# A change to a kernel

A Trainium2 kernel in Tile for eight cores. Each change is traced through the code before it is run; then its result is given, and at the end why.

## The inputs

From the reference program:

~~~python
D_MODEL = 1024
BATCH = 1
SEQ = 512
DEPTH = 2
N_MIXERS = 2
N_A_LAYERS = (DEPTH + N_MIXERS - 1) // N_MIXERS
N_B_LAYERS = DEPTH // N_MIXERS
A_HEADS = D_MODEL // 128
A_DHEAD = D_MODEL // (2 * A_HEADS)
A_VDIM = 2 * A_DHEAD
Q_BLOCK = 128
R_HEADS = max(4, D_MODEL // 256)
R_DK = D_MODEL // R_HEADS
R_DV = 2 * R_DK
CHUNK = 128
D_FF = 4 * D_MODEL
PLE_DIM = 256
EPS = 1e-6
kernel_name = "hybrid_diffattn_retnet_sqrelu_ple"
_drawn_inputs = setup_float32
def setup_float32(seed: int = 0) -> dict:
    key = jax.random.key(0)
    ks = jax.random.split(key, 24)
    f32 = jnp.float32
    def nrm(k, shape, scale):
        return jax.random.normal(k, shape, f32) * scale
    def gain(k, shape):
        return 1.0 + 0.02 * jax.random.normal(k, shape, f32)
    return {
        "x": nrm(ks[0], (BATCH, SEQ, D_MODEL), 1.0),
        "p": nrm(ks[1], (DEPTH, BATCH, SEQ, PLE_DIM), 1.0),
        "norm_mix": gain(ks[2], (DEPTH, D_MODEL)),
        "norm_mlp": gain(ks[3], (DEPTH, D_MODEL)),
        "norm_pe": gain(ks[4], (DEPTH, D_MODEL)),
        "a_w_qkv": nrm(ks[5], (N_A_LAYERS, D_MODEL, 3 * D_MODEL), D_MODEL ** -0.5),
        "a_w_o": nrm(ks[6], (N_A_LAYERS, A_HEADS * A_VDIM, D_MODEL), (A_HEADS * A_VDIM) ** -0.5),
        "a_g_q": gain(ks[7], (N_A_LAYERS, A_DHEAD)),
        "a_g_k": gain(ks[8], (N_A_LAYERS, A_DHEAD)),
        "a_lam_q1": nrm(ks[9], (N_A_LAYERS, A_DHEAD), 0.1),
        "a_lam_k1": nrm(ks[10], (N_A_LAYERS, A_DHEAD), 0.1),
        "a_lam_q2": nrm(ks[11], (N_A_LAYERS, A_DHEAD), 0.1),
        "a_lam_k2": nrm(ks[12], (N_A_LAYERS, A_DHEAD), 0.1),
        "a_g_sub": gain(ks[13], (N_A_LAYERS, A_VDIM)),
        "r_w_in": nrm(ks[14], (N_B_LAYERS, D_MODEL, 2 * R_HEADS * R_DK + 2 * R_HEADS * R_DV), D_MODEL ** -0.5),
        "r_w_out": nrm(ks[15], (N_B_LAYERS, R_HEADS * R_DV, D_MODEL), (R_HEADS * R_DV) ** -0.5),
        "r_g_gn": gain(ks[16], (N_B_LAYERS, R_DV)),
        "mlp_w1": nrm(ks[17], (DEPTH, D_MODEL, D_FF), D_MODEL ** -0.5),
        "mlp_w2": nrm(ks[18], (DEPTH, D_FF, D_MODEL), 0.5 * D_FF ** -0.5),
        "pe_w_up": nrm(ks[19], (DEPTH, PLE_DIM, D_MODEL), PLE_DIM ** -0.5),
        "pe_w_gate": nrm(ks[20], (DEPTH, D_MODEL, D_MODEL), D_MODEL ** -0.5),
    }
def setup_float32(seed=0):
    import zlib
    import numpy as np
    out = dict(_drawn_inputs(seed))
    spreads = {}
    factors = {'norm_mlp': 4.381,
     'norm_pe': 64.0,
     'a_g_q': 3.969,
     'a_g_k': 4.388,
     'a_lam_q1': 4.81,
     'a_lam_k1': 8.0,
     'a_g_sub': 3.858,
     'r_g_gn': 58.29,
     'a_lam_q2': 8.0,
     'a_lam_k2': 8.0}
    for name, (base, spread) in spreads.items():
        noise = np.random.default_rng([zlib.crc32(name.encode()), seed]).standard_normal(out[name].shape)
        drawn = base * np.exp(spread * noise) if base else spread * noise
        out[name] = __import__('jax').numpy.asarray(drawn.astype(out[name].dtype))
    for name, factor in factors.items():
        out[name] = (out[name] * factor).astype(out[name].dtype)
    return out
def setup_inputs():
    return {k: jnp.asarray(v).astype(jnp.bfloat16) for k, v in setup_float32(0).items()}
~~~

## The kernel

This version passes the check below. Parts that the changes do not touch are left out, as marked.

~~~python
import math
from contextlib import ExitStack
import concourse.bass as bass
from concourse import mybir
from concourse.masks import make_identity
AF = mybir.ActivationFunctionType
OP = mybir.AluOpType
BF = mybir.dt.bfloat16
F32 = mybir.dt.float32
F32R = mybir.dt.float32r
ALL = [list(range(8))]
EPS = 1e-6
# ... lines 13 to 18 left out
def kernel(tc, ins, outs):
# ... lines 20 to 29 left out
    ):
        def bank(dtype=F32, shape=(128, 512)):
            return pp.tile(list(shape), dtype, name="bk", tag="bk", bufs=7)
# ... lines 33 to 35 left out
        hp_ = ph.enter_context(tc.sbuf_pool(name="ph1", bufs=1))
        sp_pid = nc.sync.partition_id()
# ... lines 38 to 40 left out
        def wload(dst, src, after=None):
            d = nc.sync.dma_start(out=dst, in_=src)
            if after is not None:
                tc.add_manual_dep(d.ins, after.ins.name, SYNC, reason="weights load window")
# ... lines 45 to 48 left out
        scr = wp.tile([128, 8, 1024], BF, name="scr", tag="big", bufs=4)
        xt = [scr[:, t, :] for t in range(4)]
# ... lines 51 to 56 left out
        ident = cp.tile([128, 128], BF, name="ident")
# ... lines 58 to 78 left out
        hT = wp.tile([128, 8, 512], F32R, name="hT", tag="big", bufs=4)
        def rows(ap):
            return ap.rearrange("(k p) c -> p k c", p=128)
        def load_big(dst, src, nk, after=None):
            for k in range(0, nk, 2):
                wload(dst[:, k:k + 2, :], src[:, k:k + 2, :], after)
        def new_big(name):
            return wp.tile([128, 8, 1024], BF, name=name, tag="big", bufs=4)
        w1, w2, wg, wu = [None] * 2, [None] * 2, [None] * 2, [None] * 2
        def load_w1(i, after=None):
            w1[i] = wp.tile([128, 8, 512], BF, name=f"w1_{i}", tag="w1")
            load_big(w1[i], rows(ins["mlp_w1"][i]), 8, after)
        def load_w2(i, after=None):
            w2[i] = wp.tile([128, 4, 1024], BF, name=f"w2_{i}", tag="w2")
            load_big(w2[i], rows(ins["mlp_w2"][i]), 4, after)
        def load_wu(i, after=None):
            wu[i] = wp.tile([128, 2, 1024], BF, name=f"wu_{i}", tag="wu")
            load_big(wu[i], rows(ins["pe_w_up"][i]), 2, after)
        isrc = rows(ins["r_w_in"][0])
        osrc = rows(ins["r_w_out"][0])
        wo = new_big("wo")
        load_big(wo, rows(ins["a_w_o"][0]), 8)
        load_w1(0)
# ... lines 102 to 108 stand in the diff
        ones2 = cp.tile([128, 128], BF, name="ones2")
        nc.vector.memset(ones2[:], 0.0)
        nc.vector.memset(ones2[0:64, 0:64], 1.0)
        nc.vector.memset(ones2[64:128, 64:128], 1.0)
        zeros = cp.tile([128, 128], BF, name="zeros")
        nc.vector.memset(zeros[:], 0.0)
        onesr = cp.tile([1, 128], F32R, name="onesr")
        nc.vector.tensor_copy(onesr[:], ones[0:1, :])
        one11 = cp.tile([1, 1], F32, name="one11")
        nc.vector.memset(one11[:], 1.0)
        eps_t = cp.tile([128, 1], F32, name="eps_t")
        nc.vector.memset(eps_t[:], EPS)
        one_t = cp.tile([128, 1], F32, name="one_t")
# ... lines 122 to 142 stand in the diff
        xall = [[t[:, h] for h in range(4)] for t in xfull]
        xall.append(xall[0])
        oT = mp.tile([128, 512], BF, name="oT")
        oall = mp.tile([128, 8, 64], BF, name="oall")
        PIECES = [(0, 2), (2, 2), (4, 2), (6, 1), (7, 1)]
        part = [mp.tile([128, n, 512], BF, name=f"part{q}") for q, (_, n) in enumerate(PIECES)]
        rsb = [mp.tile([128, 8, n, 64], BF, name=f"rsb{q}") for q, (_, n) in enumerate(PIECES)]
# ... lines 150 to 156 left out
        shared = [t[:] for t in xfull] + [oall[:]] + [t[:] for t in rsb]
        shared += [rs_all[:], ssall[:], zall[0][:], zall[1][:]]
        nsem = 32
        with tc.collective(replica_groups=ALL, shared_outs=shared, sems=nsem) as cc:
# ... lines 161 to 166 left out
                s = free.pop()
                inc = cc.remote_dma_broadcast_einops(dst, src, remote_sem=s, rearrange=pat)
                cc.wait_inc(s, inc, acquire=[dst])
            def warm_pe(n):
                b = bank(F32, (128, 4, 128))
# ... lines 172 to 191 stand in the diff
            nc.vector.tensor_copy(gv0[:], gps[:])
            gmix = lambda i: gv0[:, i * 8:i * 8 + 8]
            gv = cp.tile([128, 64], F32, name="gv")
            gmlp = lambda i: gv[:, 16 + i * 8:24 + i * 8]
            gpe = lambda i: gv[:, 32 + i * 8:40 + i * 8]
            wf = [hp_.tile([128, 8, 128], F32R, name=f"wf{j}") for j in range(3)]
            def fold_qkv(j):
                nc.vector.tensor_tensor(out=wf[j][:], in0=wqkv[j],
                                        in1=gmix(0).unsqueeze(2).to_broadcast([128, 8, 128]), op=OP.mult)
            lprod = cp.tile([128, 2, 64], F32, name="lprod")
            lam4v = lam4[:].rearrange("p (a b) d -> p a b d", b=2)
            lsum = cp.tile([128, 2], F32, name="lsum")
            lexp = cp.tile([128, 2], F32, name="lexp")
            nlam = cp.tile([128, 1], F32, name="nlam")
            xln = kp.tile([128, 4], F32, name="xln")
            xrs = kp.tile([128, 4], F32, name="xrs")
            xms = kp.tile([128, 4], F32, name="xms")
            dms = hp_.tile([128, 4, 128], BF, name="dms")
            nc.scalar.activation(out=xln[:], in_=xss[:], func=AF.Ln, scale=1.0 / 1024, bias=eps_t[:, 0:1])
            nc.scalar.activation(out=xms[:], in_=xln[:], func=AF.Exp)
# ... lines 212 to 217 stand in the diff
            gsub = cp.tile([128, 1], F32, name="gsub")
            gq = cp.tile([128, 1], F32, name="gq")
            gk = gv[:, 50:51]
            def load_pT():
                pts = []
                for i in range(2):
                    pps = bank(BF, (128, 2, 64))
                    for k in range(2):
                        nc.tensor.transpose(pps[:, k, :], po[i][:, k * 128:(k + 1) * 128], ident[0:64, 0:64])
                    t = kp.tile([128, 2, 64], BF, name=f"pT{i}")
                    nc.vector.tensor_copy(t[:], pps[:])
                    pts.append(t)
                return pts
            def times_gain(res, g, name, sl=slice(0, 8)):
                t = kp.tile([128, 8, 64], F32, name=name, tag="xg", bufs=2)
                n = sl.stop - sl.start
                nc.gpsimd.tensor_tensor(out=t[:, sl, :], in0=res[:, sl, :],
                                        in1=g[:, sl].unsqueeze(2).to_broadcast([128, n, 64]), op=OP.mult)
                return t
            qps, sqs = [], []
            for j in range(2):
                ps = bank()
                for k in range(8):
                    nc.tensor.matmul(ps[:], wf[j][:, k, :], hT[:, k, :], start=k == 0, stop=k == 7)
                qps.append(ps)
                sq = sp.tile([128, 512], BF, name="sq")
                nc.scalar.activation(out=sq[:], in_=ps[:], func=AF.Square)
                sqs.append(sq)
            vps = bank(BF, (128, 64))
            nc.tensor.transpose(vps[:], vrow[:], ident[0:64, 0:64])
# ... lines 248 to 272 stand in the diff
            nc.vector.tensor_copy(lg[:], lgs[:, bass.ds(dve_pid, 1)])
            jrow = cp.tile([1, 896], F32R, name="jrow")
            for o, j in ((0, 256), (256, 384), (384, 0)):
                nc.vector.tensor_scalar(out=jrow[:, o:o + 512 - j], in0=io[:, j:512], scalar1=slope[0:1, 0:1], scalar2=None,
# ... lines 277 to 284 stand in the diff
            def v_transpose():
                vp = bank(F32, (128, 4, 128))
                for t in range(4):
                    nc.tensor.matmul(vp[:, t, :], vt[:, t * 128:(t + 1) * 128], identr[:], start=True, stop=True)
                return vp
            aT = hp_.tile([128, 4, 512], BF, name="aT")
            xres = kp.tile([128, 8, 64], F32, name="xres0", tag="xres", bufs=2)
            nc.vector.tensor_copy(xres[:], hT[:, :, bass.ds(dve_pid * 64, 64)])
            xg = times_gain(xres, gmlp(0), "xg0")
            nc.vector.scalar_tensor_tensor(out=nlam[:], in0=lexp[:, 1:2], scalar=-0.2, in1=lexp[:, 0:1],
                                           op0=OP.add, op1=OP.subtract)
            nms = hp_.tile([128, 8], F32, name="nms")
# ... lines 297 to 306 stand in the diff
                    o = 0
                    for qb in qbs:
# ... lines 309 to 314 stand in the diff
                    for c in range(2):
                        nc.tensor.matmul(pss[c][:, o:o + n], qk[0][c * 64:c * 64 + 64, qb * 128:(qb + 1) * 128],
                                         qk[1][c * 64:c * 64 + 64, 0:n], start=False, stop=True,
                                         skip_group_check=True)
                    o += n
                o = 0
                for qb in qbs:
                    n = (qb + 1) * 128
                    for c in range(2):
                        i = qb * 2 + c
                        nc.vector.reduce_max(nms[:, i:i + 1], pss[c][:, o:o + n], axis=mybir.AxisListType.X,
                                             negate=True)
                        e = hp_.tile([128, n], BF, name=f"e{i}")
                        nc.scalar.activation(out=e[:], in_=pss[c][:, o:o + n], func=AF.Exp, bias=nms[:, i:i + 1],
                                             accum_out=sums[:, i:i + 1])
                        es[i] = e
                    o += n
# ... lines 332 to 345 stand in the diff
                for kb in range(qb + 1):
# ... lines 347 to 357 stand in the diff
                                     aT[:, kb, qb * 128:(qb + 1) * 128], start=kb == 0, stop=kb == qb)
            def norm_o(po_, half):
                sq = sp.tile([128, 256], BF, name="sqh")
                nc.scalar.activation(out=sq[:], in_=po_[:], func=AF.Square)
                ss = bank(F32, (128, 256))
                nc.tensor.matmul(ss[:], ones[:], sq[:], start=True, stop=True)
                l = sp.tile([128, 256], F32, name="ol", bufs=1)
                nc.scalar.activation(out=l[:], in_=ss[:], func=AF.Ln, scale=1.0 / 128, bias=eps_t[:, 0:1])
                r = sp.tile([128, 256], F32, name="or_", bufs=1)
# ... lines 367 to 392 stand in the diff
            nc.gpsimd.affine_select(out=dtab[:], in_=dtab[:], pattern=[[1, 512]], compare_op=OP.is_ge,
                                    fill=0.0, base=0, channel_multiplier=-1)
            pT = load_pT()
            warm_pe(4)
            def project_out(nk, lhs, rhs, xres, xg, g, xb_t, ig, name, pre=None):
                banks = [bank(F32, (128, 2, 64)) for _ in range(4)]
                if pre is not None:
                    for q in range(4):
                        nc.tensor.matmul(banks[q][:].rearrange("p a b -> p (a b)"), zeros[:], ident[:],
                                         start=True, stop=False, skip_group_check=True)
                        for mm in range(2):
                            for j, k in enumerate(pre):
                                i = nc.tensor.matmul(banks[q][:, mm, :], lhs(k, q * 2 + mm), rhs(k),
                                                     start=False, stop=False, skip_group_check=True)
                nr = kp.tile([128, 8, 64], F32, name=name, tag="xres", bufs=2)
                ks = [k for k in range(nk) if pre is None or k not in pre]
                for q in range(4):
                    for mm in range(2):
                        m = q * 2 + mm
                        for j, k in enumerate(ks):
                            last = nc.tensor.matmul(banks[q][:, mm, :], lhs(k, m), rhs(k),
                                                    start=pre is None and j == 0, stop=j == len(ks) - 1,
                                                    skip_group_check=True)
                    for mm in range(2):
                        m = q * 2 + mm
                        nc.vector.scalar_tensor_tensor(out=xb_t[:, m, :], in0=banks[q][:, mm, :],
                                                       scalar=g[:, m:m + 1], in1=xg[:, m, :], op0=OP.mult, op1=OP.add)
                    gather(xall[ig][q], xb_t[:, 2 * q:2 * q + 2, :], "R p k t -> S p k R t")
                for q in range(4):
                    nc.vector.tensor_tensor(out=nr[:, 2 * q:2 * q + 2, :], in0=banks[q][:],
                                            in1=xres[:, 2 * q:2 * q + 2, :], op=OP.add)
                return nr, last
            def xk(i, k):
                return xall[i][k // 2][:, k % 2, :, :]
            def square(xr, sl, sq):
                nc.scalar.activation(out=sq[:, sl, :], in_=xr[:, sl, :], func=AF.Square)
            def own_logs(st, name):
                l = kp.tile([128, 64], F32, name=name, tag="ownl", bufs=2)
                nc.scalar.activation(out=l[:], in_=st[:], func=AF.Ln, scale=1.0 / 1024, bias=eps_t[:, 0:1])
                return l
            def stat_mm(st, sq, ks):
                for k in ks:
                    nc.tensor.matmul(st[:], ones[:], sq[:, k, :], start=k == 0, stop=k == 7)
            def up_proj(i, g):
                u = bank(F32, (128, 8, 64))
                for m in range(8):
                    for k in range(2):
# ... lines 440 to 446 stand in the diff
                nc.gpsimd.tensor_tensor(out=tg[:], in0=t[:], in1=g.unsqueeze(2).to_broadcast([128, 8, 64]), op=OP.mult)
                return t, tg
            def mlp_ple(i, ig, xres, gnext, xb_t, send, hook, warm):
                warm_pe(warm)
                sq = sp.tile([128, 8, 64], BF, name="sqo")
                square(xres, slice(0, 8), sq)
                hp = [bank() for _ in range(4)]
                for q in range(4):
                    for m in range(4):
                        for k in (2 * q, 2 * q + 1):
                            mm_ = nc.tensor.matmul(hp[m][:], w1[i][:, k, m * 128:(m + 1) * 128], xk(ig, k),
                                                   start=k == 0, stop=k == 7)
                    hook(q, mm_)
# ... lines 460 to 462 left out
                for m in range(4):
                    rl = hp_.tile([128, 512], F32 if m == 3 else BF, name=f"rl{m == 3}", bufs=1 if m == 3 else 2)
                    nc.scalar.activation(out=rl[:], in_=hp[m][:], func=AF.Relu)
                    h = hp_.tile([128, 512], BF, name=f"h{m}")
                    if m == 3:
                        nc.scalar.activation(out=h[:], in_=rl[:], func=AF.Square)
                    else:
                        nc.vector.scalar_tensor_tensor(out=h[:], in0=hp[m][:], scalar=0.0, in1=rl[:],
                                                       op0=OP.max, op1=OP.mult)
                    hh.append(h)
                l = own_logs(st, f"lm{i}")
                rs2 = kp.tile([128, 64], F32, name=f"rs2_{i}", tag="rs2")
                nc.scalar.activation(out=rs2[:], in_=l[:], func=AF.Exp, scale=-1.0)
# ... lines 476 to 481 stand in the diff
                def ffn_out(ms, fouter):
                    pss = [bank() for _ in ms]
                    for a, b in ([(f, j) for f in range(4) for j in range(len(ms))] if fouter else
                                 [(f, j) for j in range(len(ms)) for f in range(4)]):
                        nc.tensor.matmul(pss[b][:], w2[i][:, a, ms[b] * 128:(ms[b] + 1) * 128], hh[a][:],
                                         start=a == 0, stop=a == 3)
                    for j, m in enumerate(ms):
                        q = next(q for q, (m0, n) in enumerate(PIECES) if m0 <= m < m0 + n)
                        m0, n = PIECES[q]
                        if m % 2 == 0:
                            nc.scalar.copy(part[q][:, m - m0, :], pss[j][:])
                        else:
                            nc.vector.tensor_copy(part[q][:, m - m0, :], pss[j][:])
                        if m == m0 + n - 1:
                            scatter(rsb[q][:], part[q][:], "R p m (S t) -> S p R m t")
                sq2 = sp.tile([128, 8, 64], BF, name="sqo")
                state = {}
# ... lines 499 to 515 stand in the diff
                                                in1=gnext[:, sl].unsqueeze(2).to_broadcast([128, n, 64]), op=OP.mult)
                def gate_piece(q):
                    m0, n = PIECES[q]
                    if q == 0:
                        state["z"] = [bank(F32, (128, 4, 64)) for _ in range(2)]
                        state["st"] = stat_bank()
                        for h in range(2):
                            nc.tensor.matmul(state["z"][h][:].rearrange("p a b -> p (a b)"), zeros[:], hh[0][:, 0:256],
                                             start=True, stop=False, skip_group_check=True)
                    for m in range(8):
                        for k in range(m0, m0 + n):
                            nc.tensor.matmul(state["z"][m // 4][:, m % 4, :], wg[i][:, k, m * 128:(m + 1) * 128],
                                             nb[:, k, :], start=False, stop=k == 7, skip_group_check=True)
                    stat_mm(state["st"], sq2, range(m0, m0 + n))
                ffn_out([0, 1, 2], True)
                ffn_out([3], False)
                up, upg = up_proj(i, gnext)
# ... lines 533 to 551 stand in the diff
                base = nrg if gnext is not None else nr
                sgs = []
                def gate_fn(h):
                    sl = slice(2 * h, 2 * h + 2)
# ... lines 556 to 605 stand in the diff
            xres = mlp_ple(0, 0, xres, gmix(1), xb[1], send0, hook0, 3)
            warm_pe(8)
# ... lines 608 to 614 stand in the diff
                    for k in (2 * q, 2 * q + 1):
                        mm_ = nc.tensor.matmul(qps[c][:], win[:, k, c * 128:(c + 1) * 128], xk(1, k),
                                               start=k == 0, stop=k == 7)
                if q == 1:
                    st = stat_bank()
                    stat_mm(st, sq, range(8))
# ... lines 621 to 627 stand in the diff
            qkT = []
            for c in range(4):
                t = hp_.tile([128, 512], BF, name=f"rqk{c}")
                if c % 2:
                    nc.vector.tensor_copy(t[:], qps[c][:])
                else:
                    nc.scalar.copy(t[:], qps[c][:])
                qkT.append(t)
# ... lines 636 to 644 left out
            nc.vector.scalar_tensor_tensor(out=rcs[:], in0=rc0[:], scalar=1.0 / 16, in1=rc0[:], op0=OP.mult,
                                           op1=OP.mult)
            erl = hp_.tile([1, 512], F32, name="erl", tag="gc")
            nc.scalar.activation(out=erl[:], in_=rs_flat[0:1, :], func=AF.Ln)
# ... lines 649 to 651 left out
            def ret_gate(e):
# ... lines 653 to 661 left out
                sg = hp_.tile([128, 512], F32, name="gsg")
# ... lines 663 to 695 left out
            sqs = []
            for e in range(2):
# ... lines 698 to 702 left out
                nc.scalar.activation(out=sq[:], in_=ps[:], func=AF.Square)
                sqs.append(sq)
                nc.vector.scalar_tensor_tensor(out=zT[e][:], in0=ps[:], scalar=gv[:, 51 + e:52 + e], in1=g2[e][:],
                                               op0=OP.mult, op1=OP.mult)
                if e == 0:
                    scatter(zall[0][:], zT[0][:], "R p (S t) -> S p R t")
            for e in range(2):
                nc.tensor.matmul(rss[:], ones[:], sqs[e][:], start=False, stop=e == 1)
            nc.scalar.copy(ssT[:], rss[:])
            scatter(ssall[:], ssT[:], "R p (S t) -> S p R t")
            scatter(zall[1][:], zT[1][:], "R p (S t) -> S p R t")
            hs = hp_.tile([128, 4, 64], F32, name="hs")
            sv = ssall[:].rearrange("p (h b) t -> p h b t", b=2)
            nc.vector.tensor_tensor(out=hs[:], in0=sv[:, :, 0, :], in1=sv[:, :, 1, :], op=OP.add)
            hl = hp_.tile([128, 4, 64], F32, name="hl")
            nc.scalar.activation(out=hl[:], in_=hs[:], func=AF.Ln, scale=1.0 / 512)
            hf = hp_.tile([128, 4, 64], F32, name="hf")
            nc.scalar.activation(out=hf[:], in_=hl[:], func=AF.Exp, scale=-0.5)
            zn = [hp_.tile([128, 8, 64], BF, name=f"zn{e}") for e in range(2)]
            for e in range(2):
# ... lines 723 to 728 stand in the diff
            wg[1] = new_big("wg_1")
            def hook1(q, mm_):
                if q == 0:
                    load_w2(1, mm_)
                    load_wu(1, mm_)
                if q == 1:
                    load_big(wg[1], rows(ins["pe_w_gate"][1]), 8, mm_)
            yT = kp.tile([128, 8, 64], BF, name="yT")
            ydst = [xfull[1 - q // 2][0:64, (q % 2) * 2:(q % 2) * 2 + 2] for q in range(4)]
            def send1(h):
                for q in (h,):
                    yp = bank(BF, (64, 2, 128))
                    for k in range(2):
                        nc.tensor.transpose(yp[:, k, :], yT[:, q * 2 + k, :], ident[:])
                    nc.scalar.copy(yb[q], yp[:].rearrange("p a b -> p (a b)"))
# ... lines 744 to 746 left out
            mlp_ple(1, 2, xres, None, yT, send1, hook1, 3)
            ph.close()
        order.__exit__(None, None, None)
~~~

## The check

Each version is built for the chip and then run in the instruction-level simulator with its race detector on. The run must end, and the outputs must be finite and agree with the reference within bounds. A version can fail by a data race, a semaphore race, a deadlock, NaN or inf, wrong values, a read of memory that it has not written, or a refusal by the build. The simulator fills memory that was never written with NaN and refuses most reads of bytes that still belong to an earlier tile. Tile gives a tile its slot at its first write; tiles of one tag take their slots in the order in which the code first writes them, while other ready work may be reordered; a deadlock over slots is found when the kernel is built.

## Change 1, to the kernel above

~~~diff
--- before.py
+++ after.py
@@ -102,7 +102,7 @@
         load_w2(0)
         load_wu(0)
         wg[0] = new_big("wg_0")
-        load_big(wg[0], rows(ins["pe_w_gate"][0]), 4)
+        load_big(wg[0], rows(ins["pe_w_gate"][0]), 8)
         nc.scalar.preload_act_table_set("natural_log_exp_and_others")
         ones = cp.tile([128, 128], BF, name="ones")
         nc.vector.memset(ones[:], 1.0)
@@ -122,21 +122,6 @@
         nc.vector.memset(one_t[:], 1.0)
         leps = cp.tile([1, 1], F32, name="leps")
         nc.vector.memset(leps[:], math.log(256 * EPS))
-        slopes = cp.tile([128, 8], F32, name="slopes")
-        lgs = cp.tile([128, 8], F32, name="lgs")
-        for h in range(8):
-            nc.gpsimd.memset(slopes[:, h:h + 1], 2.0 ** (-(h + 1)))
-            nc.gpsimd.memset(lgs[:, h:h + 1], math.log(1.0 - 2.0 ** (-5 - h // 2)))
-        io = hp_.tile([1, 512], F32, name="io")
-        nc.gpsimd.iota(io[:], pattern=[[1, 512]], base=-511, channel_multiplier=0,
-                       allow_small_or_imprecise_dtypes=True)
-        cmask = cp.tile([128, 128], BF, name="cmask")
-        nc.gpsimd.memset(cmask[:], 0.0)
-        nc.gpsimd.affine_select(out=cmask[:], in_=cmask[:], pattern=[[-1, 128]], compare_op=OP.is_ge,
-                                fill=-1.0e30, base=0, channel_multiplier=1)
-        io2 = hp_.tile([128, 512], F32, name="io2")
-        nc.gpsimd.iota(io2[:], pattern=[[1, 512]], base=0, channel_multiplier=-1,
-                       allow_small_or_imprecise_dtypes=True)
         dtab = cp.tile([128, 512], F32, name="dtab")
         xb = [mp.tile([128, 8, 64], BF, name=f"xb{i}") for i in range(3)]
         xfull = [mp.tile([128, 4, 2, 8, 64], BF, name=f"xfull{i}") for i in range(2)]
@@ -172,20 +157,38 @@
                 for w in range(n):
                     nc.tensor.matmul(b[:], zeros[:], zeros[:].unsqueeze(1).to_broadcast([128, 4, 128]),
                                      start=w == 0, stop=w == n - 1)
-            warm_pe(6)
+            warm_pe(4)
             xss = kp.tile([128, 4], F32, name="xss")
             def square_x(t):
-                nc.scalar.activation(out=scr[:, 7, :], in_=xt[t], func=AF.Square, accum_out=xss[:, t:t + 1])
+                if t < 2:
+                    nc.vector.scalar_tensor_tensor(out=part[0][:].rearrange("p a b -> p (a b)"), in0=xt[t], scalar=1.0,
+                                                   in1=xt[t], op0=OP.mult, op1=OP.mult, accum_out=xss[:, t:t + 1])
+                else:
+                    nc.scalar.activation(out=scr[:, 7, :], in_=xt[t], func=AF.Square, accum_out=xss[:, t:t + 1])
+            slopes = cp.tile([128, 8], F32, name="slopes")
+            lgs = cp.tile([128, 8], F32, name="lgs")
+            for h in range(8):
+                nc.gpsimd.memset(slopes[:, h:h + 1], 2.0 ** (-(h + 1)))
+                nc.gpsimd.memset(lgs[:, h:h + 1], math.log(1.0 - 2.0 ** (-5 - h // 2)))
+            io = hp_.tile([1, 512], F32, name="io")
+            nc.gpsimd.iota(io[:], pattern=[[1, 512]], base=-511, channel_multiplier=0,
+                           allow_small_or_imprecise_dtypes=True)
+            cmask = cp.tile([128, 128], BF, name="cmask")
+            nc.gpsimd.memset(cmask[:], 0.0)
+            nc.gpsimd.affine_select(out=cmask[:], in_=cmask[:], pattern=[[-1, 128]], compare_op=OP.is_ge,
+                                    fill=-1.0e30, base=0, channel_multiplier=1)
+            io2 = hp_.tile([128, 512], F32, name="io2")
+            nc.gpsimd.iota(io2[:], pattern=[[1, 512]], base=0, channel_multiplier=-1,
+                           allow_small_or_imprecise_dtypes=True)
             for t in range(4):
                 tp = bank(BF, (128, 8, 128))
                 for k in range(8):
                     nc.tensor.transpose(tp[:, k, :], xt[t][:, k * 128:(k + 1) * 128], ident[:])
                 nc.vector.tensor_copy(hT[:, 0:4, t * 128:(t + 1) * 128], tp[:, 0:4, :])
                 nc.scalar.copy(hT[:, 4:8, t * 128:(t + 1) * 128], tp[:, 4:8, :])
-                if t in (1, 2):
-                    square_x(t - 1)
             square_x(2)
             square_x(3)
+            warm_pe(5)
             gps = bank(BF, (128, 16))
             nc.tensor.transpose(gps[:], vrow0[:], ident[0:16, 0:16])
             gv0 = cp.tile([128, 16], F32, name="gv0")
@@ -212,6 +215,17 @@
             nc.scalar.activation(out=xrs[:], in_=xln[:], func=AF.Exp, scale=-0.5)
             fold_qkv(0)
             fold_qkv(1)
+            fold_qkv(2)
+            win = new_big("win")
+            def load_win(j, after=None):
+                c0 = ((sp_pid >> 1) * 256, (sp_pid >> 1) * 256 + 1024, sp_pid * 256 + 4096, sp_pid * 256 + 2048)[j]
+                o = (0, 256, 768, 512)[j]
+                for k in (0, 4):
+                    wload(win[:, k:k + 4, o:o + 256], isrc[:, k:k + 4, bass.ds(c0, 256)], after)
+            load_win(0)
+            load_win(1)
+            square_x(0)
+            square_x(1)
             for t in range(4):
                 nc.vector.tensor_scalar(out=dms[:, t, :], in0=ident[:], scalar1=xms[:, t:t + 1], scalar2=64 * EPS,
                                         op0=OP.mult, op1=OP.mult)
@@ -248,25 +262,6 @@
             nc.vector.tensor_copy(gv[:], vps[:])
             nc.vector.tensor_scalar(out=gsub[:], in0=gv[:, 48:49], scalar1=0.8, scalar2=None, op0=OP.mult)
             nc.vector.tensor_scalar(out=gq[:], in0=gv[:, 49:50], scalar1=0.125, scalar2=None, op0=OP.mult)
-            fold_qkv(2)
-            vtp = bank()
-            qk = []
-            def vT_proj(ks):
-                for k in ks:
-                    nc.tensor.matmul(vtp[:], wf[2][:, k, :], hT[:, k, :], start=k == 0, stop=k == 7)
-            for j in range(2):
-                ss = bank()
-                nc.tensor.matmul(ss[:], ones[:], dms[:].rearrange("p a b -> p (a b)"), start=True, stop=False)
-                nc.tensor.matmul(ss[:], ones2[:], sqs[j][:], start=False, stop=True)
-                l = hp_.tile([128, 512], F32, name=f"qkl{j}", tag="qkl")
-                nc.scalar.activation(out=l[:], in_=ss[:], func=AF.Ln, scale=1.0 / 64)
-                r = hp_.tile([128, 512], F32, name=f"qkr{j}", tag="qkr")
-                nc.scalar.activation(out=r[:], in_=l[:], func=AF.Exp, scale=-0.5)
-                t = hp_.tile([128, 512], F32R, name=f"qk{j}")
-                nc.vector.scalar_tensor_tensor(out=t[:], in0=qps[j][:], scalar=gq[:, 0:1] if j == 0 else gk,
-                                               in1=r[:], op0=OP.mult, op1=OP.mult)
-                qk.append(t)
-            vT_proj(range(8))
             slope = cp.tile([128, 1], F32, name="slope")
             nc.vector.tensor_copy(slope[:], slopes[:, bass.ds(dve_pid, 1)])
             lg = cp.tile([128, 1], F32, name="lg")
@@ -277,8 +272,27 @@
                                         op0=OP.mult)
             nc.gpsimd.tensor_tensor(out=lprod[:], in0=lam4v[:, :, 0, :], in1=lam4v[:, :, 1, :], op=OP.mult)
             nc.vector.reduce_sum(lsum[:], lprod[:], axis=mybir.AxisListType.X)
+            vtp = bank()
+            qk = []
+            def vT_proj(ks):
+                for k in ks:
+                    nc.tensor.matmul(vtp[:], wf[2][:, k, :], hT[:, k, :], start=k == 0, stop=k == 7)
+            for j in range(2):
+                ss = bank()
+                nc.tensor.matmul(ss[:], ones[:], dms[:].rearrange("p a b -> p (a b)"), start=True, stop=False)
+                nc.tensor.matmul(ss[:], ones2[:], sqs[j][:], start=False, stop=True)
+                vT_proj(range(4 * j, 4 * j + 4))
+                l = hp_.tile([128, 512], F32, name=f"qkl{j}", tag="qkl")
+                nc.scalar.activation(out=l[:], in_=ss[:], func=AF.Ln, scale=1.0 / 64)
+                r = hp_.tile([128, 512], F32, name=f"qkr{j}", tag="qkr")
+                nc.scalar.activation(out=r[:], in_=l[:], func=AF.Exp, scale=-0.5)
+                t = hp_.tile([128, 512], F32R, name=f"qk{j}")
+                nc.vector.scalar_tensor_tensor(out=t[:], in0=qps[j][:], scalar=gq[:, 0:1] if j == 0 else gk,
+                                               in1=r[:], op0=OP.mult, op1=OP.mult)
+                qk.append(t)
             nc.scalar.activation(out=lexp[:], in_=lsum[:], func=AF.Exp)
             vt = hp_.tile([128, 512], F32R, name="vt")
+            nc.scalar.copy(vt[:], vtp[:])
             identr = hp_.tile([128, 128], F32R, name="identr")
             nc.gpsimd.tensor_copy(identr[:], ident[:])
             v = hp_.tile([128, 4, 128], BF, name="v")
@@ -297,10 +311,11 @@
             sums = hp_.tile([128, 8], F32, name="sums")
             rc = hp_.tile([128, 8], F32, name="rc")
             es, dg = {}, {}
-            def scores(qbs):
+            pre = {}
+            def score_bias(qbs):
                 w = sum((qb + 1) * 128 for qb in qbs)
                 o0 = 0 if len(qbs) == 2 else 384 + 512 - w
-                pss = [bank() for _ in range(2)]
+                pss = pre[qbs[0]] = [bank() for _ in range(2)]
                 for c in range(2):
                     nc.tensor.matmul(pss[c][:, 0:w], onesr[:], jrow[:, o0:o0 + w], start=True, stop=False,
                                      skip_group_check=True)
@@ -309,6 +324,8 @@
                         o += (qb + 1) * 128
                         nc.tensor.matmul(pss[c][:, o - 128:o], ident[:], cmask[:], start=False, stop=False,
                                          skip_group_check=True)
+            def scores(qbs):
+                pss = pre[qbs[0]]
                 o = 0
                 for qb in qbs:
                     n = (qb + 1) * 128
@@ -332,14 +349,15 @@
             def diags(qb, n):
                 i = qb * 2
                 nc.vector.reciprocal(out=rc[:, i:i + n], in_=sums[:, i:i + n])
+                nc.vector.tensor_scalar(out=rc[:, i + 1:i + n:2], in0=rc[:, i + 1:i + n:2], scalar1=nlam[:, 0:1],
+                                        scalar2=None, op0=OP.mult)
                 for c in range(n):
                     d = hp_.tile([128, 128], BF, name=f"dg{i + c}", tag="dg", bufs=8)
-                    if c % 2 == 0:
+                    if n == 4:
+                        nc.scalar.activation(out=d[:], in_=ident[:], func=AF.Copy, scale=rc[:, i + c:i + c + 1])
+                    else:
                         nc.vector.tensor_scalar(out=d[:], in0=ident[:], scalar1=rc[:, i + c:i + c + 1], scalar2=None,
                                                 op0=OP.mult)
-                    else:
-                        nc.vector.tensor_scalar(out=d[:], in0=ident[:], scalar1=rc[:, i + c:i + c + 1],
-                                                scalar2=nlam[:, 0:1], op0=OP.mult, op1=OP.mult)
                     dg[i + c] = d
             def combine(qb):
                 tp = bank(F32, (128, 4, 128))
@@ -347,11 +365,8 @@
                     for c in range(2):
                         nc.tensor.matmul(tp[:, kb, :], es[qb * 2 + c][:, kb * 128:(kb + 1) * 128], dg[qb * 2 + c][:],
                                          start=c == 0, stop=c == 1)
-                h = (qb + 2) // 2
-                qs = slice(qb * 128, (qb + 1) * 128)
-                nc.vector.tensor_copy(aT[:, 0:h, qs], tp[:, 0:h, :])
-                if qb >= 1:
-                    nc.scalar.copy(aT[:, h:qb + 1, qs], tp[:, h:qb + 1, :])
+                cp_ = nc.vector.tensor_copy if qb >= 2 else nc.scalar.copy
+                cp_(aT[:, 0:qb + 1, qb * 128:(qb + 1) * 128], tp[:, 0:qb + 1, :])
             def weighted(qb, po_):
                 for kb in range(qb + 1):
                     nc.tensor.matmul(po_[:, (qb % 2) * 128:(qb % 2) * 128 + 128], v[:, kb, :],
@@ -367,26 +382,29 @@
                 nc.scalar.activation(out=r[:], in_=l[:], func=AF.Exp, scale=-0.5)
                 nc.vector.scalar_tensor_tensor(out=oT[:, half * 256:(half + 1) * 256], in0=po_[:], scalar=gsub[:, 0:1],
                                                in1=r[:], op0=OP.mult, op1=OP.mult)
+            score_bias([3])
+            score_bias([2])
             scores([3])
             scores([2])
-            nc.vector.tensor_copy(vt[:], vtp[:])
+            score_bias([1, 0])
             diags(3, 2)
             scores([1, 0])
+            vp = v_transpose()
             diags(2, 2)
-            vp = v_transpose()
             combine(3)
+            combine(2)
             diags(0, 4)
             nc.vector.tensor_tensor(out=v[:], in0=vp[:], in1=xrs[:].unsqueeze(2).to_broadcast([128, 4, 128]),
                                     op=OP.mult)
-            combine(2)
             poh = [bank(F32, (128, 256)) for _ in range(2)]
             combine(1)
             combine(0)
             weighted(3, poh[1])
             weighted(2, poh[1])
-            norm_o(poh[1], 1)
             weighted(1, poh[0])
             weighted(0, poh[0])
+            norm_o(poh[1], 1)
+            warm_pe(1)
             norm_o(poh[0], 0)
             scatter(oall[:], oT[:], "R p (S t) -> S p R t")
             nc.scalar.activation(out=dtab[:], in_=io2[:], func=AF.Exp, scale=lg[:, 0:1])
@@ -440,7 +458,7 @@
                         nc.tensor.matmul(u[:, m, :], wu[i][:, k, m * 128:(m + 1) * 128], pT[i][:, k, :],
                                          start=k == 0, stop=k == 1)
                 t = kp.tile([128, 8, 64], F32, name=f"up{i}", tag="up", bufs=2)
-                nc.scalar.copy(t[:], u[:])
+                nc.scalar.activation(out=t[:], in_=u[:], func=AF.Copy, scale=0.5)
                 if g is None:
                     return t, t
                 tg = kp.tile([128, 8, 64], F32, name=f"upg{i}", tag="up", bufs=2)
@@ -476,6 +494,7 @@
                 nr = kp.tile([128, 8, 64], F32, name=f"xmlp{i}", tag="xres", bufs=2)
                 nb = kp.tile([128, 8, 64], BF, name=f"xmlpb{i}", tag="xmlpb")
                 gp = gpe(i)
+                xpg = times_gain(xres, gp, f"xpg{i}", slice(6, 8))
                 nrg = None
                 if gnext is not None:
                     nrg = kp.tile([128, 8, 64], F32, name=f"xmlpg{i}", tag="xg", bufs=2)
@@ -499,17 +518,19 @@
                 def reduce_piece(q):
                     m0, n = PIECES[q]
                     sl = slice(m0, m0 + n)
-                    if q == 0:
-                        state["sps"] = bank(F32, (128, 8, 64))
-                    sps = state["sps"]
+                    sps = bank(F32, (128, n, 64))
                     for r in range(8):
-                        nc.tensor.matmul(sps[:, sl, :], ident[:], rsb[q][:, r, :, :], start=r == 0, stop=r == 7)
+                        nc.tensor.matmul(sps[:], ident[:], rsb[q][:, r, :, :], start=r == 0, stop=r == 7)
                     tmp = hp_.tile([128, 2, 64], F32, name="mtmp", bufs=2)
                     rb = rs2[:].unsqueeze(1).to_broadcast([128, n, 64])
-                    nc.vector.tensor_tensor(out=tmp[:, 0:n, :], in0=sps[:, sl, :], in1=rb, op=OP.mult)
+                    nc.vector.tensor_tensor(out=tmp[:, 0:n, :], in0=sps[:], in1=rb, op=OP.mult)
+                    if n == 1:
+                        nc.vector.scalar_tensor_tensor(out=nb[:, m0, :], in0=tmp[:, 0, :], scalar=gp[:, m0:m0 + 1],
+                                                       in1=xpg[:, m0, :], op0=OP.mult, op1=OP.add)
                     nc.vector.tensor_tensor(out=nr[:, sl, :], in0=tmp[:, 0:n, :], in1=xres[:, sl, :], op=OP.add)
-                    nc.vector.tensor_tensor(out=nb[:, sl, :], in0=nr[:, sl, :],
-                                            in1=gp[:, sl].unsqueeze(2).to_broadcast([128, n, 64]), op=OP.mult)
+                    if n > 1:
+                        nc.vector.tensor_tensor(out=nb[:, sl, :], in0=nr[:, sl, :],
+                                                in1=gp[:, sl].unsqueeze(2).to_broadcast([128, n, 64]), op=OP.mult)
                     square(nr, sl, sq2)
                     if gnext is not None:
                         nc.gpsimd.tensor_tensor(out=nrg[:, sl, :], in0=nr[:, sl, :],
@@ -533,19 +554,20 @@
                 ffn_out([4, 5], False)
                 reduce_piece(0)
                 ffn_out([6], False)
+                gate_piece(0)
                 reduce_piece(1)
-                gate_piece(0)
                 ffn_out([7], False)
                 gate_piece(1)
                 reduce_piece(2)
                 reduce_piece(3)
                 gate_piece(2)
+                gate_piece(3)
                 reduce_piece(4)
-                gate_piece(3)
                 gate_piece(4)
                 l = own_logs(state["st"], f"lp{i}")
                 r = kp.tile([128, 64], F32, name=f"rp{i}", tag="rp")
                 nc.scalar.activation(out=r[:], in_=l[:], func=AF.Exp, scale=-0.5)
+                nc.scalar.preload_act_table_set("exp_and_others")
                 nr2 = None
                 if gnext is not None:
                     nr2 = kp.tile([128, 8, 64], F32, name=f"xple{i}", tag="xres", bufs=2)
@@ -556,50 +578,39 @@
                     zt = hp_.tile([128, 2, 64], F32, name=f"zt{h}")
                     nc.vector.tensor_tensor(out=zt[:], in0=state["z"][h // 2][:, (h % 2) * 2:(h % 2) * 2 + 2, :],
                                             in1=r[:].unsqueeze(1).to_broadcast([128, 2, 64]), op=OP.mult)
-                    nc.vector.tensor_scalar(out=zt[:], in0=zt[:], scalar1=-44.0, scalar2=None, op0=OP.max)
-                    nc.scalar.activation(out=zt[:], in_=zt[:], func=AF.Exp, scale=-1.0)
-                    nc.scalar.activation(out=zt[:], in_=zt[:], func=AF.Ln, bias=one_t[:, 0:1])
                     sg = hp_.tile([128, 2, 64], F32, name=f"sg{h}")
-                    nc.scalar.activation(out=sg[:], in_=zt[:], func=AF.Exp, scale=-1.0)
+                    nc.scalar.activation(out=sg[:], in_=zt[:], func=AF.Tanh, scale=0.5)
                     sgs.append(sg)
                 def apply_fn(h):
                     sl = slice(2 * h, 2 * h + 2)
                     gu = hp_.tile([128, 2, 64], F32, name=f"gu{h}")
-                    nc.vector.tensor_tensor(out=gu[:], in0=sgs[h][:], in1=upg[:, sl, :], op=OP.mult)
+                    nc.vector.scalar_tensor_tensor(out=gu[:], in0=sgs[h][:], scalar=1.0, in1=upg[:, sl, :], op0=OP.add,
+                                                   op1=OP.mult)
                     nc.vector.tensor_tensor(out=xb_t[:, sl, :], in0=gu[:], in1=base[:, sl, :], op=OP.add)
                     send(h)
-                gate_fn(0)
-                gate_fn(1)
-                gate_fn(2)
-                apply_fn(0)
-                gate_fn(3)
-                apply_fn(1)
-                apply_fn(2)
-                apply_fn(3)
+                for h in range(4):
+                    gate_fn(h)
+                for h in range(4):
+                    apply_fn(h)
                 if gnext is not None:
+                    nc.scalar.preload_act_table_set("natural_log_exp_and_others")
                     for h in range(4):
                         sl = slice(2 * h, 2 * h + 2)
-                        nc.vector.tensor_tensor(out=nr2[:, sl, :], in0=sgs[h][:], in1=up[:, sl, :], op=OP.mult)
+                        nc.vector.scalar_tensor_tensor(out=nr2[:, sl, :], in0=sgs[h][:], scalar=1.0, in1=up[:, sl, :],
+                                                       op0=OP.add, op1=OP.mult)
                         nc.vector.tensor_tensor(out=nr2[:, sl, :], in0=nr2[:, sl, :], in1=nr[:, sl, :], op=OP.add)
                 return nr2
             xres, mark = project_out(8, lambda k, m: wo[:, k, m * 128:(m + 1) * 128], lambda k: oall[:, k, :],
                                      xres, xg, gmlp(0), xb[0], 0, "xres1")
             ph.close()
             hp_ = ph.enter_context(tc.sbuf_pool(name="ph2", bufs=1, reuse_waits="tile"))
-            win = new_big("win")
+            wout = [new_big("wout0"), None]
             def hook0(q, mm_):
                 if q == 0:
-                    for k in (4, 6):
-                        wload(wg[0][:, k:k + 2, :], rows(ins["pe_w_gate"][0])[:, k:k + 2, :], mm_)
+                    load_win(2, mm_)
+                    load_win(3, mm_)
                 if q == 1:
-                    c0 = (sp_pid >> 1) * 256
-                    for k in (0, 4):
-                        wload(win[:, k:k + 4, 0:256], isrc[:, k:k + 4, bass.ds(c0, 256)], mm_)
-                        wload(win[:, k:k + 4, 256:512], isrc[:, k:k + 4, bass.ds(c0 + 1024, 256)], mm_)
-                if q == 2:
-                    for k in (0, 4):
-                        wload(win[:, k:k + 4, 768:1024], isrc[:, k:k + 4, bass.ds(sp_pid * 256 + 4096, 256)], mm_)
-                        wload(win[:, k:k + 4, 512:768], isrc[:, k:k + 4, bass.ds(sp_pid * 256 + 2048, 256)], mm_)
+                    load_big(wout[0], osrc[:, 0:8, :], 8, mm_)
             def send0(h):
                 for q in (h,):
                     gather(xall[1][q], xb[1][:, 2 * q:2 * q + 2, :], "R p k t -> S p k R t")
@@ -608,7 +619,6 @@
             sq = sp.tile([128, 8, 64], BF, name="sqo")
             square(xres, slice(0, 8), sq)
             xg = times_gain(xres, gmlp(1), "xg1")
-            wout = [new_big("wout0"), None]
             qps = [bank() for _ in range(4)]
             for q in range(4):
                 for c in range(4):
@@ -621,7 +631,6 @@
                     l1 = own_logs(st, "l1")
                     nc.scalar.activation(out=rs_own[:], in_=l1[:], func=AF.Exp, scale=-0.5)
                     gather(rs_all[:], rs_own[:], "R p t -> S p R t")
-            load_big(wout[0], osrc[:, 0:8, :], 8, mm_)
             wout[1] = new_big("wout1")
             load_big(wout[1], osrc[:, 8:16, :], 8, mm_)
             load_w1(1, mm_)
@@ -723,6 +732,7 @@
                 nc.vector.tensor_tensor(out=zn[e][:].rearrange("p (h b) t -> p h b t", b=2),
                                         in0=zall[e][:].rearrange("p (h b) t -> p h b t", b=2),
                                         in1=hf[:].unsqueeze(2).to_broadcast([128, 4, 2, 64]), op=OP.mult)
+            warm_pe(9)
             xres, mark = project_out(16, lambda k, m: wout[k // 8][:, k % 8, m * 128:(m + 1) * 128],
                                      lambda k: zn[k % 2][:, k // 2, :], xres, xg, gmlp(1), xb[2], 2, "xres4",
                                      pre=range(0, 16, 2))
~~~

### Trace

1. The hunks, in order.
- `wg[0]` load: 8 row blocks instead of 4 (tag "big", bufs=4).
- Removed `slopes`, `lgs`, `io`, `cmask`, `io2` from before the collective block.
- `warm_pe(6)` becomes `warm_pe(4)`; `square_x` uses VectorE into `part[0]` for t<2; the constants are created here; the calls for t=0,1 leave the transpose loop; `warm_pe(5)` is added.
- `fold_qkv(2)`, `win` (tag "big"), `load_win(0/1)`, then `square_x(0)` and `square_x(1)`, after the `xrs` activation.
- The `qk` block moves below the slope and `lprod` work, and `vT_proj` is split 4+4; `vt` is copied earlier on ScalarE.
- `score_bias` is split out of `scores` through dict `pre`.
- `diags`: `nlam` is folded into `rc`; ScalarE is used for n=4. `combine`: one evacuation copy.
- The order of scores/combine/norm changes, with `warm_pe(1)`.
- `up_proj` scales by 0.5; `xpg` is added; `reduce_piece` gets its own bank per piece.
- Gate order, Tanh and act-table preloads change.
- `hook0` and the places of the `wout0` loads change; `warm_pe(9)` is added.

2. Tag "big". First writes in code order: `scr`, `wo`, `wg_0`, `hT`, then `win`, `wout0`, `wout1`, `wg_1`. `hT` is 8*512*4 = 16384 bytes and the others 8*1024*2 = 16384, so four equal slots. `wg[0]` now gets k=0..7 at the start, and `hook0` no longer loads 4 and 6. All of it is written once, by `load_big(wg[0], ..., 8)`.

3. Can `win` deadlock on its slot? Its first write, `wload(win[:, k:k + 4, o:o + 256], ...)`, needs `scr` released. The printed readers of `scr` include `square_x(0)` and `square_x(1)`, which the code places after `load_win(1)`. They run on VectorE, read `xt[t]` and write `part[0]` and `xss`; neither needs `win`. The DMA waits on the sync queue while VectorE proceeds, so no cycle follows from the printed lines.

4. `load_win` columns: j=0 puts 0:256, j=1 256:512, j=2 offset 768, j=3 offset 512; sources 0, +1024, 4096, 2048. These are the pairs the removed code used, and k=0 and k=4 cover all eight blocks. Every byte of `win` is loaded before the `qps[c]` matmuls.

5. `xss`. Who writes each column before `xln` reads it? The tile is `kp.tile([128, 4], F32, name="xss")`, and its only printed writers are the `accum_out=xss[:, t:t + 1]` outputs.
- In the old loop, t=1 called `square_x(0)` and t=2 called `square_x(1)`; then came `square_x(2)` and `square_x(3)`. All four columns were written before `nc.scalar.activation(out=xln[:], in_=xss[:], func=AF.Ln, ...)`.
- In the new code the loop t=0,1,2,3 contains no `square_x`. After it come `square_x(2)` (column 2) and `square_x(3)` (column 3).
- Next come `gps`, `gv0`, and the unchanged lines for `xln` and `xms`. They are old lines 210 and 211; the hunk at 212 starts with `xrs`.
- Only after `xrs`, three folds and two `load_win` calls stand `square_x(0)` and `square_x(1)`.

6. Could dependency tracking put the squares first? Dependencies follow the order in which the code traces accesses. `xln` reads `xss[:, 0:4]`, and `square_x(0)` writes column 0 later, so the edge is write-after-read: the square must wait for the Ln. Reordering of ready work cannot cross it. Columns 0 and 1 are therefore read with no prior write, on every schedule. No printed memset fills `xss`.

7. What follows from that read? If it is let through, the NaN fill goes through `Ln` into `xln[:, 0:2]`, then `xms` and `xrs`. `dms[:, t, :]` for t=0,1 takes `xms[:, t:t + 1]`, and the `ones` × `dms` matmul carries NaN into `ss`, hence `qk`. `v` is also multiplied by `xrs`. Nothing recomputes `xln`. The later writes repair no consumer. This is a read of unwritten bytes first and NaN second.

8. `part[0]` as junk output: 2*512 BF elements match `xt[t]` of 1024. Later `ffn_out` writes the same tile and is ordered after it. The Trainium skill does not say whether this instruction form takes an accumulator output.

9. `vT_proj(range(4 * j, 4 * j + 4))`: j=0 issues k=0..3 with start at k=0; j=1 issues k=4..7 with stop at k=7. `vtp` has its own bank, so the start flags of `ss` clear another bank's bits only. The copy into `vt` follows both halves.

10. `score_bias`/`scores`. For [3], w=512, o0=384; for [2], w=384, o0=512; for [1, 0], w=384, o0=0. Start is set in the first matmul over 0:w, and the later ones have start=False. `pre[3]`, `pre[2]`, `pre[1]` are all filled before use. Six score banks plus `vp` make seven; `tp` for `combine(3)` can take a bank freed by the exponentials of [3], which need nothing from `tp`. `vp` is held until `v` is written, but `combine(2)` can take the other freed bank. No cycle shows.

11. `diags`: n=2 scales the slice `i+1:i+2`, n=4 columns 1 and 3; both are `c` odd, as before. `nlam` is written earlier. The ScalarE scale is a [128,1] pointer, which the Trainium skill (ScalarE: Activation LUTs) allows.

12. Gate algebra: sigmoid(z) = 0.5(1 + tanh(z/2)). `up` and `upg` both carry 0.5, and both users add 1.0 to `sg` before multiplying. The same page puts tanh in `exp_and_others`, which is preloaded.

13. `reduce_piece` for n=1: `nb = tmp*gp + xpg`, where `xpg` holds `xres*gp` for columns 6 and 7; pieces 3 and 4 use exactly m0=6 and 7. Correct. Tag "xg" with two slots: `xpg0` follows `xg0`, and `xmlpg0` takes the slot of `xg0`, whose last read is in `project_out`. `gate_piece(0)` needs `nb` and `sq2` for blocks 0 and 1, written by `reduce_piece(0)` before it; `gate_piece(3)` follows `reduce_piece(3)`, and piece 4 likewise.

14. Ranking. The deciding fault is step 5: certain on every schedule, and early in the run. The NaN of step 7 is its consequence, so the name of the failure depends on whether the unwritten read is reported as such or as the NaN it yields. The forecast is a read of never-written memory, in `xss[:, 0:2]` at the `xln` activation, with a NaN report as the near alternative.

Verdict before the run: it reads memory that it has not written, or goes out of bounds (chance of passing: 3 in 100).

### Result

The version read memory that it had not written, or went out of bounds.

~~~text
concourse.bass_interp.WorkerFailure: Worker process crashed during simulation: 1 (exit code 1), 2 (exit code 1), 3 (exit code 1), 4 (exit code 1), 5 (exit code 1), 6 (exit code 1), 7 (exit code 1), 8 (exit code 1)
Worker 1 raised RuntimeError: Attempt to read data for sbuf tensor xss_232 (id: 53) accessed memory that's partially uninitialized
(The other workers' errors are in this exception's `raised`, and on stderr.)
~~~

## Trying a fix

Step 5 found this fault: `xss_232` is `xss`, "partially uninitialized" because columns 0 and 1 have no writer before the `xln` activation. The late `square_x(0)` and `square_x(1)` set it off. A repair must write both columns before that read, still on VectorE.

~~~diff
--- before.py
+++ after.py
@@ -211,4 +211,6 @@
             xms = kp.tile([128, 4], F32, name="xms")
             dms = hp_.tile([128, 4, 128], BF, name="dms")
+            square_x(0)
+            square_x(1)
             nc.scalar.activation(out=xln[:], in_=xss[:], func=AF.Ln, scale=1.0 / 1024, bias=eps_t[:, 0:1])
             nc.scalar.activation(out=xms[:], in_=xln[:], func=AF.Exp)
@@ -225,6 +227,4 @@
             load_win(0)
             load_win(1)
-            square_x(0)
-            square_x(1)
             for t in range(4):
                 nc.vector.tensor_scalar(out=dms[:, t, :], in0=ident[:], scalar1=xms[:, t:t + 1], scalar2=64 * EPS,
~~~

All four columns of `xss` now have a writer before `xln` reads them, and the activation waits for both engines. No tile or byte is added, and the last printed readers of `scr` now precede the first write of `win`. What remains open is the accumulator output of `scalar_tensor_tensor`, never reached in a checked value so far, and a later fault in banks or gate order that the first one hid. Both look less likely than a pass. Chance of passing: 84 in 100.

The patched version passed the check.

The run confirms the missing writers and, within the whole patch, the VectorE squares' `accum_out`; the patched version was not run on a chip. It cures the fault and keeps both squares outside the transpose loop, giving up only their place after `load_win(1)`. "Still on VectorE" serves the change, not the cure: a write of `xss` by either engine would do. Directly after `square_x(3)` is another place to mend.

## Why change 1 failed

Dependencies follow code order, so a write traced after a read waits behind it and can never supply it. The order of the write and the read comes from the code, and the refusal of the read from the message. The original kernel was protected by `if t in (1, 2):` with `square_x(t - 1)` inside the loop. A chip would be harmed too (not run): the Ln gets leftover bytes for two columns, which `xms` and `xrs` pass on to `dms` and `v`.

The trace in hindsight. The forecast of the trace was right. Step 5 decided it by listing the writers ahead of the Ln, and step 6 closed the escape that scheduling could put the squares first. The result settles step 14's doubt between an unwritten read and a NaN: the read is refused, so step 7's NaN chain is never reached. Step 8's doubt about the accumulator output is settled for the build and simulator only, since the patched version keeps that form for t=0 and t=1. Step 3 argued from printed readers of `scr`; the patched version moves its two late readers ahead of `win`, so it does not test that step. The failing version does bear out its conclusion: a deadlock over slots is found when the kernel is built, and that version reached the simulator. The trace named no second fault, and the passing run shows none.

To carry over. When writes that fill parts of a tile are moved or split between engines, list every part's writer and confirm that each stands in code order before the first instruction that reads that part.
